# A change to a kernel

A Trainium2 kernel in Tile. Each change is traced through the code before it is run; then its result is given, and at the end why.

## The inputs

From the reference program:

~~~python
D_MODEL = 1024
BATCH = 1
SEQ = 256
DEPTH = 2
HEAD_DIM = 64
D_MIX = D_MODEL
N_HEADS_A = 4
N_HEADS_B = 4
N_HEADS_C = D_MIX // HEAD_DIM - N_HEADS_A - N_HEADS_B
ROPE_DIM = HEAD_DIM // 4
ROPE_THETA = 500000.0
MOBA_BLOCK = 256
MOBA_TOPK = 3
DSA_TOPK = 256
IDX_HEADS = 8
IDX_DIM = 64
Q_BLOCK = 128
D_FF = 2816
N_MOD = 9
RMS_EPS = 1e-6
NEG = -1e30
SPLIT_SIZES = (N_HEADS_A * HEAD_DIM, N_HEADS_A * HEAD_DIM, N_HEADS_A * HEAD_DIM,
               N_HEADS_B * HEAD_DIM, N_HEADS_B * HEAD_DIM, N_HEADS_B * HEAD_DIM,
               IDX_HEADS * IDX_DIM, IDX_DIM, IDX_HEADS,
               N_HEADS_C * HEAD_DIM, N_HEADS_C * HEAD_DIM, N_HEADS_C * HEAD_DIM)
D_IN = sum(SPLIT_SIZES)
DEPTH_2 = 4
N_MIXERS = 3
N_A = (DEPTH_2 + 2) // 3
N_B = (DEPTH_2 + 1) // 3
N_C = DEPTH_2 // 3
EPS = 1e-6
CONV_W = 4
N_MEM = 256
M_D_INNER = 2 * D_MODEL
M_HEAD_DIM = 64
M_HEADS = M_D_INNER // M_HEAD_DIM
M_GROUPS = 8
M_STATE = 128
M_IN = M_D_INNER + M_CONV_DIM + M_HEADS
def setup_inputs(seed=0):
    out = dict(first_inputs(seed))
    for name, value in second_inputs(seed + 1).items():
        if name != "x":
            out[name + "_2"] = value
    return out
def setup_inputs(seed=0):
    import zlib
    import numpy as np
    out = dict(_drawn_inputs(seed))
    spreads = {}
    factors = {'qk_g': 8.0,
     'out_g': 3.321,
     'ln_xattn_2': 8.0,
     'ln_mem_2': 8.0,
     'ln_ffn_2': 2.743,
     'm_conv_b_2': 6.522,
     'm_d_2': 4.96,
     'm_norm_w_2': 3.453,
     'h_lower_bounds_2': 8.0,
     'h_norm_w_2': 7.475,
     'g_a_log_2': 2.693,
     'g_norm_w_2': 8.0,
     'f_conv_b_2': 8.0}
    for name, (base, spread) in spreads.items():
        noise = np.random.default_rng([zlib.crc32(name.encode()), seed]).standard_normal(out[name].shape)
        drawn = base * np.exp(spread * noise) if base else spread * noise
        out[name] = __import__('jax').numpy.asarray(drawn.astype(out[name].dtype))
    for name, factor in factors.items():
        out[name] = (out[name] * factor).astype(out[name].dtype)
    return out
~~~

## The kernel

This version passes the check below. Parts that the changes do not touch are left out, as marked.

~~~python
from contextlib import ExitStack, contextmanager
import numpy as np
import concourse.bass as bass
import concourse.tile as tile
from concourse import mybir
F32 = mybir.dt.float32
F32R = mybir.dt.float32r
BF16 = mybir.dt.bfloat16
AF = mybir.ActivationFunctionType
OP = mybir.AluOpType
AX = mybir.AxisListType
PSUM = bass.MemoryType.PSUM
P = 128
T = 256
D = 1024
KC = D // P
FF = 2816
DEPTH = 2
DEPTH2 = 4
EPS = 1e-6
BIG = -1e30
COLS = [
    ("ln_mem", 32), ("norm_g", 48), ("b_ada", 144), ("out_g", 16),
    ("ln_mix", 32), ("ln_xattn", 32), ("ln_ffn", 32), ("final", 8),
    ("m_conv_w", 256), ("m_conv_b", 64), ("m_dt_bias", 2), ("m_a_log", 2), ("m_d", 32),
    ("m_norm_w", 32), ("h_lb", 32), ("h_norm_w", 1), ("g_conv_w", 128), ("g_a_log", 1),
    ("g_dt_bias", 1), ("g_norm_w", 1), ("f_conv_w", 264), ("f_conv_b", 88),
]
NMEM = 32
COFF, NCOL = {}, 0
for _n, _w in COLS:
    COFF[_n] = NCOL
    NCOL += _w
CONSTS = ["ident", "upper", "lstrict", "ntri", "tri64", "ctri64", "block64", "supper"]
# ... lines 35 to 37 left out
    same = (r // 64) == (c // 64)
# ... lines 39 to 56 left out
def _prepare(i):
    i = {k: np.ascontiguousarray(np.asarray(v)) for k, v in i.items()}
    def cols(a):
        return a.reshape(-1, P).T
    def pad(a):
        out = np.zeros((a.shape[0], P), a.dtype)
        out[:, : a.shape[1]] = a
        return out.T
    def pad32(a):
        out = np.zeros((a.shape[0], P), a.dtype)
        out[:, 32 : 32 + a.shape[1]] = a
        return out.T
    def up(w, order=None):
        lead, n = w.shape[:-2], w.shape[-1]
        w = w.reshape(-1, KC, P, n // P, P)
        if order is not None:
            w = w[:, :, :, order]
        nb = w.shape[3]
        w = w.reshape(-1, KC, P, nb // 2, 2 * P).transpose(0, 3, 2, 1, 4)
        return np.ascontiguousarray(w).reshape(*lead, nb // 2, P, KC * 2 * P)
    def down(w):
        lead, k = w.shape[:-2], w.shape[-2]
        w = w.reshape(-1, k // 256, 2, P, D).transpose(0, 1, 3, 2, 4)
        return np.ascontiguousarray(w).reshape(*lead, k // 256, P, 2 * D)
    def wide(w):
        lead, n = w.shape[:-2], w.shape[-1]
        w = w.reshape(-1, 2, 4, P, n).transpose(0, 1, 3, 2, 4)
        return np.ascontiguousarray(w).reshape(*lead, 2, P, 4 * n)
    def flat(w):
        lead, n = w.shape[:-2], w.shape[-1]
        w = w.reshape(-1, KC, P, n).transpose(0, 2, 1, 3)
        return np.ascontiguousarray(w).reshape(*lead, P, KC * n)
# ... lines 89 to 122 left out
    order = [b for g in range(8) for b in (16 + 2 * g, 17 + 2 * g, 32 + g, 40 + g, 2 * g, 2 * g + 1)]
    o["min"] = up(w[..., : 48 * P], order)
    o["mdt"] = flat(pad128(w[..., 48 * P :]))
    o["mout"] = down(i["m_out_w_2"])
# ... lines 127 to 135 left out
    o["gab"] = flat(pad128(np.concatenate([w[..., 6144:6160], z16, w[..., 6160:6176]], axis=-1)))
    o["gout"] = down(i["g_out_w_2"])
    w = i["f_up_2"]
    o["fg"], o["fu"], o["fd"] = up(w[..., :FF]), up(w[..., FF:]), down(i["f_down_2"])
    return o
def _shape_like(prepared):
    return {k: v.shape for k, v in prepared.items()}
class Normed:
    def __init__(self, net, e, sums, cols=False, out=None):
        self.net, self.e, self.sums, self.cols, self.out, self.r, self.then = net, e, sums, cols, out, None, None
    def finish(self):
        self.r = self.net.rstd(self.sums, self.cols, self.out)
        if self.then is not None:
            self.then()
class Net:
    def __init__(self, tc, a, out):
        self.tc, self.nc, self.a, self.out = tc, tc.nc, a, out
        self.es = ExitStack()
        pool = lambda name, bufs, **k: self.es.enter_context(tc.tile_pool(name=name, bufs=bufs, **k))
# ... lines 155 to 157 left out
        self.hp = pool("act", 1)
        self.tp = None
        self.ps = pool("ps", 2, space=PSUM)
        self.dp = pool("dram", 1, space=bass.MemoryType.DRAM)
        self.side = []
        self.pieces, self.share, self.first, self.r0 = 2, 0, False, None
        self.chain, self.linked = False, None
        self.table, self.used, self.loaded = None, [], None
# ... lines 166 to 168 left out
    def phase(self, name):
        before = self.tp
        with self.tc.tile_pool(name=self.name(name), bufs=2, reuse_waits="tile") as p:
            self.tp = p
            yield
        self.tp = before
    def name(self, s):
        self.n += 1
        return f"{s}{self.n}"
    def t(self, shape, tag, dtype=F32, bufs=None, pool=None):
        pool = pool or self.tp
        k = {} if bufs is None else {"bufs": bufs}
        return pool.tile(list(shape), dtype, tag=tag, name=self.name(tag), **k)
    def bank(self, tag, bufs):
        return self.ps.tile([P, 512], F32, tag=tag, name=self.name(tag), bufs=bufs)
    def acc_bank(self):
        return self.bank("acc", 4)
    def up_bank(self):
        return self.bank("up", 2)
    def ms_bank(self):
        return self.bank("ms", 2)
    def col(self, name, k=0, w=1):
        o = COFF[name] + k
        return self.cols[:, o : o + w]
    def split(self, src, hi, lo, engine=None):
        a = self.nc.scalar.activation(hi, src, AF.Copy)
        return a, (engine or self.nc.vector).tensor_tensor(lo, src, hi.bitcast(F32), op=OP.subtract)
    def slab(self, src, n=2048):
# ... lines 197 to 202 left out
        for k in range(0, n, m):
            if self.first:
                self.nc.sync.dma_start(w[:, k : k + m], src[:, k : k + m])
            e = self.nc.gpsimd if n - k <= self.share * m else self.nc.vector
            s = self.split(w[:, k : k + m], hi[:, k : k + m], lo[:, k : k + m], e)
            if self.slabs == 2:
# ... lines 209 to 212 left out
    def up_slab(self, src):
        h, l = self.slab(src)
        return h.rearrange("p (k n) -> p k n", k=KC), l.rearrange("p (k n) -> p k n", k=KC)
    def down_slab(self, src):
        h, l = self.slab(src)
        return h.rearrange("p (k n) -> p k n", k=2), l.rearrange("p (k n) -> p k n", k=2)
    def mm(self, out, lhsT, rhs, start, stop):
        self.link(self.nc.tensor.matmul(out, lhsT=lhsT, rhs=rhs, start=start, stop=stop, skip_group_check=True))
    def link(self, ins):
        if self.chain:
            self.after(ins, self.linked)
        self.linked = ins
    @contextmanager
    def chained(self):
        before, self.chain = self.chain, True
        yield
        self.chain = before
    def mm3(self, out, a, b, start, stop):
        self.mm(out, a[0], b[0], start, False)
        self.mm(out, a[0], b[1], False, False)
        self.mm(out, a[1], b[0], False, stop)
    def transpose(self, out, src, n=P):
        self.link(self.nc.tensor.transpose(out, src, self.ident[:n, :n]))
    def rsqrt(self, out, src, scale):
        self.act(out, src, AF.Ln, bias=self.eps, scale=scale)
        self.act(out, out, AF.Exp, scale=-0.5)
    def newton(self, r, src, scale, n):
        nc = self.nc
        v, w = self.t([P, n], "nwv"), self.t([P, n], "nww")
        nc.vector.tensor_scalar(v, src, scale, EPS, op0=OP.mult, op1=OP.add)
        nc.vector.tensor_tensor(w, r, r, op=OP.mult)
        nc.vector.tensor_tensor(w, w, v, op=OP.mult)
        nc.vector.tensor_scalar(w, w, -0.5, 1.5, op0=OP.mult, op1=OP.add)
        nc.vector.tensor_tensor(r, r, w, op=OP.mult)
    def after(self, ins, before):
        if before is not None:
            self.tc.add_manual_dep(
                ins.ins, before.ins.name,
                mybir.DependencyInfo(mybir.DependencyClass.NoSync, mybir.DependencyReason.DATA), reason="order",
            )
        return ins
    def act(self, out, src, func, **k):
        name = "silu_and_others" if func == AF.Silu else "natural_log_exp_and_others"
        if name != self.table:
            self.loaded = self.nc.scalar.preload_act_table_set(name)
            for ins in self.used:
                self.after(self.loaded, ins)
            self.table, self.used = name, []
        self.used.append(self.after(self.nc.scalar.activation(out, src, func, **k), self.loaded))
    def silu(self, out, src, bias=0.0):
        self.act(out, src, AF.Silu, bias=bias)
    def load_cols(self):
        k = COFF["ln_mem"] + NMEM
        self.nc.sync.dma_start(self.cols[:, k:], self.a["cols"][:, k:])
    def load_first(self):
        self.cols = self.cp.tile([P, NCOL], F32, name="cols")
        k = COFF["ln_mem"] + NMEM
        self.nc.sync.dma_start(self.cols[:, :k], self.a["cols"][:, :k])
    def tables(self):
        self.x = None
        self.memr, self.memr_tile = None, self.cp.tile([P, T + 2], F32, name="memr")
        self.keys = [self.dp.tile([P, KC * T], F32, name=f"memk{i}") for i in range(DEPTH2)]
        self.values = [self.dp.tile([P, 2 * D], F32, name=f"memv{i}") for i in range(DEPTH2)]
    def load_x(self):
        self.x = self.cp.tile([P, KC, T], F32, name="xT")
        self.nc.sync.dma_start(self.x, self.a["xT"].rearrange("p (k t) -> p k t", k=KC))
    def start_consts(self):
        nc, c = self.nc, self.cp
        self.ones = c.tile([P, P], F32, name="ones")
        nc.vector.memset(self.ones, 1.0)
        self.nones = c.tile([P, P], F32, name="nones")
        nc.vector.memset(self.nones, -1.0)
        self.eps = c.tile([P, 1], F32, name="eps")
        nc.vector.memset(self.eps, EPS)
        self.one = c.tile([P, 1], F32, name="one")
        nc.vector.memset(self.one, 1.0)
        self.silu_c = None
        self.mod = c.tile([P, DEPTH, 72], F32, name="mod")
        self.modA = c.tile([P, DEPTH, 3, 8], F32, name="modA")
        self.modG = c.tile([P, DEPTH, 3, 8], F32, name="modG")
    def load_consts(self):
        nc, a, c = self.nc, self.a, self.cp
        nk = len(CONSTS) * P
        k = c.tile([P, nk + 64], F32, name="consts")
# ... lines 297 to 300 left out
        self.qkg = c.tile([P, DEPTH, 4, 64], F32, name="qkg")
        nc.sync.dma_start(self.qkg, a["qkg"].rearrange("p (l k d) -> p l k d", l=DEPTH, k=4))
        self.identb = c.tile([P, P], BF16, name="identb")
        nc.vector.tensor_copy(self.identb, self.ident)
        self.causb = c.tile([P, P], BF16, name="causb")
# ... lines 306 to 308 left out
        self.strictb = c.tile([P, P], BF16, name="strictb")
# ... lines 310 to 346 left out
    def run_side(self, n=1):
        for _ in range(n):
            if self.side:
                self.ada_slab(*self.side.pop(0))
    def need(self, l, chunk):
        while any(s[0] == l and s[1] // 4 == chunk for s in self.side):
            self.run_side()
    def mod_cols(self, l, i):
        nc = self.nc
        self.need(l, 3 * i)
        self.need(l, 3 * i + 1)
        m = self.mod[:, l].rearrange("p (i j n) -> p i j n", i=3, j=3)
        A = self.modA[:, l, i]
        nc.vector.scalar_tensor_tensor(
            A, m[:, i, 1], 1.0, self.col("norm_g", (l * 3 + i) * 8, 8), op0=OP.add, op1=OP.mult
        )
        return A, m[:, i, 0]
    def mod_gate(self, l, i, f):
        self.need(l, 3 * i + 2)
        m = self.mod[:, l].rearrange("p (i j n) -> p i j n", i=3, j=3)
        if f == 1.0:
            return m[:, i, 2]
        G = self.modG[:, l, i]
        self.nc.vector.tensor_scalar(G, m[:, i, 2], f, None, op0=OP.mult)
        return G
# ... lines 372 to 386 left out
    def sums_of(self, x):
        q = None
        for b in range(4):
            q = self.square_sums(b, x, q)
        return q
    def rstd(self, parts, cols=False, r=None):
        n = T + 2 if cols else T
        ss = self.ms_bank()[:, :n]
        for k, v in enumerate(parts):
            self.mm(ss[:, :T], self.ones, v, k == 0, k == 2)
        if cols:
            for t in range(2):
                for k, v in enumerate(parts):
                    self.mm(ss[:, T + t : T + t + 1], v[:, t * P : (t + 1) * P], self.ones[:, :1], False, k == 2)
        r = (self.t([P, T + 2], "nr", pool=self.hp) if r is None else r)[:, :n]
        self.rsqrt(r, ss, 1.0 / D)
        return r
# ... lines 404 to 419 left out
    def norm(self, gain, cols=False):
        e = [self.t([P, KC, T], "h" + k, F32R, pool=self.hp) for k in "hl"]
        return Normed(self, e, self.parts_of(self.x, gain, *e), cols)
    def norm_shift(self, gain, shift):
        nc, x = self.nc, self.x
        self.ep = self.tc.tile_pool(name=self.name("early"), bufs=1, side="right", reuse_waits="tile")
# ... lines 426 to 431 left out
        def rest():
            for n in range(KC):
                y = self.t([P, T], "hy", pool=self.hp, bufs=2)
                z = self.t([P, T], "hz")
                (nc.gpsimd if n % 3 else nc.vector).tensor_tensor(z, x[:, n], e.r, op=OP.mult)
                nc.scalar.activation(y, z, AF.Identity, bias=shift[:, n : n + 1], scale=gain[:, n : n + 1])
                self.split(y, h[0][:, n], h[1][:, n])
# ... lines 439 to 444 left out
    def early_done(self):
        self.ep.__exit__(None, None, None)
    def scale(self, out, ps, r):
        n = out.shape[1]
        self.nc.vector.tensor_tensor(
            out, ps.rearrange("p (b t) -> p b t", b=n), r[:, :T].unsqueeze(1).to_broadcast([P, n, T]), op=OP.mult
        )
    def project(self, src, n, tag, bufs=2, bank=None):
        w = self.up_slab(src)
        ps = (bank or self.up_bank)()
        self.up_pair([ps[:, :T], ps[:, T:]], w, n)
        y = self.t([P, 2, T], tag, bufs=bufs)
        self.scale(y, ps, n.r)
        return y
    def accs(self):
        b = [self.acc_bank() for _ in range(4)]
        return [b[n // 2][:, (n % 2) * T : (n % 2 + 1) * T] for n in range(8)]
    def down_step(self, acc, w, j, g, first, last, banks=range(4)):
        for n in [2 * b + k for b in banks for k in range(2)]:
            c = slice(n * P, (n + 1) * P)
            self.mm3(acc[n], (w[0][:, j, c], w[1][:, j, c]), g, first and n % 2 == 0, last)
    def down_pair(self, acc, w, g, first, last):
        for banks in [range(b, b + 1) for b in range(4)] if last else [range(4)]:
            for j in range(2):
                self.down_step(acc, w, j, g(j), first and j == 0, last and j == 1, banks)
    def up_block(self, out, w, j, h, first, last=True):
        c = slice(j * P, (j + 1) * P)
        for k in range(KC):
            self.mm3(out, (w[0][:, k, c], w[1][:, k, c]), (h[0][:, k], h[1][:, k]), first and k == 0, last and k == KC - 1)
# ... lines 474 to 490 left out
    def split_act(self, g, tag="g"):
        hi = self.t([P, T], tag + "h", F32R)
        lo = self.t([P, T], tag + "l", F32R)
        self.split(g, hi, lo)
        return hi, lo
    def residual(self, acc, gate=None):
        for n in range(8):
            if gate is None:
                self.nc.vector.tensor_tensor(self.x[:, n], acc[n], self.x[:, n], op=OP.add)
            else:
                self.nc.vector.scalar_tensor_tensor(
                    self.x[:, n], acc[n], gate[:, n : n + 1], self.x[:, n], op0=OP.mult, op1=OP.add
                )
# ... lines 504 to 506 left out
        def step(s, g):
            w = self.down_slab(down[s])
            self.down_pair(acc, w, lambda j: [x[:, j * T : (j + 1) * T] for x in g], s == 0, s == ns - 1)
# ... lines 510 to 554 left out
        acc = self.glu(part, a["w2"][l, i], lambda s: self.run_side(1 + s % 2))
        self.residual(acc, self.mod_gate(l, 2 * i, 0.5))
    def proj_tokens(self, name, l, n, h):
        return self.proj_tokens_from(self.a[name][l], n, h)
    def proj_tokens_from(self, src, n, h):
        ps = [self.up_bank()[:, :n] for _ in range(2)]
        for q in range(2):
            self.proj_half(ps, src, n, h, q)
        return ps
    def proj_half(self, ps, src, n, h, q):
        w = self.slab(src[q], 4 * n)
        wh, wl = (v.rearrange("p (k n) -> p k n", k=4) for v in w)
        for t in range(2):
            c = slice(t * P, (t + 1) * P)
            for k in range(4):
                kk = 4 * q + k
                self.mm3(ps[t], (h[0][:, kk, c], h[1][:, kk, c]), (wh[:, k], wl[:, k]), kk == 0, kk == KC - 1)
# ... lines 572 to 584 left out
    def tok_slab(self, l, n, h, out):
        ps = self.up_bank()
        self.proj_pair(ps, self.up_slab(self.a["wtok"][l, n]), h)
        self.nc.scalar.activation(out, ps.rearrange("p (t n) -> p t n", t=2), AF.Copy)
# ... lines 589 to 724 left out
    def head_norm(self, bank, l, p, oh, ol):
        nc = self.nc
        ps = bank[:, :T]
        sq = self.t([P, 2, T], "nsq", pool=self.hp, bufs=2)[:, 0]
        nc.scalar.activation(sq, ps, AF.Square)
        ss = bank[:, T:]
        self.mm(ss, self.block64, sq, False, True)
        r = self.t([P, T], "rstd", pool=self.hp, bufs=2)
        self.rsqrt(r, ss, 1.0 / 64)
        y = self.t([P, T], "hy", pool=self.hp, bufs=2)
        nc.vector.scalar_tensor_tensor(y, ps, self.col("out_g", l * 8 + p), r, op0=OP.mult, op1=OP.mult)
        self.split(y, oh[:, p], ol[:, p])
# ... lines 737 to 797 left out
    def mem_load(self):
        m = self.t([P, KC, T], "mem", bufs=1)
        src = self.a["memT"].rearrange("p (k t) -> p k t", k=KC)
        for k in range(0, KC, 2):
            self.nc.sync.dma_start(m[:, k : k + 2], src[:, k : k + 2])
        return m
# ... lines 804 to 826 left out
    def proj_pair(self, ps, w, h):
        for t in range(2):
            c = slice(t * P, (t + 1) * P)
            for k in range(KC):
                self.mm3(
                    ps[:, t * T : (t + 1) * T], (h[0][:, k, c], h[1][:, k, c]), (w[0][:, k], w[1][:, k]),
                    t == 0 and k == 0, k == KC - 1,
                )
# ... lines 835 to 846 left out
            def go(*hs):
                for h in hs:
                    next(heads[h], None)
# ... lines 850 to 852 left out
            def down(s, j):
                self.down_step(acc, w[s], j, (oh[:, 2 * s + j], ol[:, 2 * s + j]), s == 0 and j == 0, False)
# ... lines 855 to 880 left out
        ps = self.up_bank()
# ... lines 882 to 931 left out
    def softplus(self, out, v, bias, n, tag):
        nc = self.nc
        e = self.t([P, T], tag)[:n]
        nc.scalar.activation(out, v, AF.Identity, bias=bias)
        nc.scalar.activation(e, out, AF.Abs)
        self.act(e, e, AF.Exp, scale=-1.0)
        self.act(e, e, AF.Ln, bias=self.one[:n])
        nc.vector.scalar_tensor_tensor(out, out, 0.0, e, op0=OP.max, op1=OP.add)
    def mamba(self, i):
# ... lines 941 to 944 left out
        ps = self.up_bank()[:, :T]
# ... lines 946 to 968 left out
        at = self.t([32, T], "mat", bufs=1)
        nc.vector.tensor_scalar(at[:, :P], sm[:32, 128:256], -1.0, None, op0=OP.mult)
        nc.vector.tensor_copy(at[:, P:], sm[:32, 256:384])
        ad = self.dp.tile([32, T], F32, name=self.name("mad"))
# ... lines 973 to 992 left out
    def out_proj(self, w, gh, gl, n, gate=None):
        acc = self.accs()
        for s in range(n):
            ws = self.down_slab(w[s])
            self.down_pair(acc, ws, lambda j: (gh[:, 2 * s + j], gl[:, 2 * s + j]), s == 0, s == n - 1)
        self.residual(acc, gate)
    def mamba_project(self, ia, g, k, n):
        y = self.project(self.a["min"][ia, 3 * g + k], n, ("mps", "mps", "mz")[k], bank=(self.up_bank, self.acc_bank)[k % 2])
        if k == 2:
            return y
        blks = ((2 * g, 2 * g + 1), (16 + g, 24 + g))[k]
        v, y = y, self.t([P, 2, T], ("mx", "mbc")[k])
        for b in range(2):
            self.conv(
                v[:, b], "m_conv_w", ia * 128, 4, 32, blks[b], y[:, b], self.col("m_conv_b", ia * 32 + blks[b])
            )
        return y
    def mamba_group(self, ia, g, v, tail, dk, ns, ad, mask, yh, yl):
# ... lines 1011 to 1014 left out
        for y in v:
            self.silu(y, y)
        tr = self.ms_bank()
        for t in range(2):
            for b in range(2):
# ... lines 1020 to 1025 left out
        )
        cb = self.ms_bank()
        self.mm(cb[:, 0:256], bc[:, 0, 0:P], bc[:, 1], True, True)
        self.mm(cb[:, 256:384], bc[:, 0, P:], bc[:, 1, P:], False, True)
# ... lines 1030 to 1033 left out
        y = self.t([P, 2, T], "my")
        yp = self.acc_bank()
        ms = []
        for k in range(4):
            hd = 4 * g + k
            m = self.t([P, 384], "mm", bufs=4)
            nc.vector.tensor_scalar(m[:, :T], d[:, k], ns[:, 0, hd : hd + 1], 0.0, op0=OP.add, op1=OP.min)
            nc.vector.tensor_scalar(m[:, T:], d[:, k, P:], ns[:, 1, hd : hd + 1], 0.0, op0=OP.add, op1=OP.min)
            self.act(m, m, AF.Exp)
            nc.vector.tensor_tensor(m, m, cbs, op=OP.mult)
# ... lines 1044 to 1059 left out
        def finish():
            ss = self.ms_bank()[:, :T]
            self.mm(ss, self.ones, sq[:, 0], True, True)
            r = self.t([P, T], "rstd", pool=self.hp, bufs=2)
            self.rsqrt(r, ss, 1.0 / 256)
            for b in range(2):
                f = self.t([P, T], "hy", pool=self.hp, bufs=2)
                k = 2 * g + b
                nc.vector.scalar_tensor_tensor(
                    f, y[:, b], self.col("m_norm_w", ia * 16 + k), r, op0=OP.mult, op1=OP.mult
                )
                self.split(f, yh[:, k], yl[:, k])
        yield finish
    def hgrn(self, i):
# ... lines 1074 to 1076 left out
        mx = self.t([P, 8], "lbm", bufs=1)
        nc.vector.tensor_tensor(mx, lbs[:, 0], lbs[:, 1], op=OP.max)
        for l in range(2, DEPTH2):
            nc.vector.tensor_tensor(mx, mx, lbs[:, l], op=OP.max)
        le = self.t([P, DEPTH2, 8], "lbe", bufs=1)
        nc.vector.tensor_tensor(le, lbs, mx.unsqueeze(1).to_broadcast([P, DEPTH2, 8]), op=OP.subtract)
# ... lines 1083 to 1110 left out
    def hgrn_pair(self, p, n, lb, ln1, v, zeroed, yh, yl):
# ... lines 1112 to 1116 left out
        self.act(e, f, AF.Exp, scale=-1.0)
        nc.gpsimd.tensor_scalar(e, e, 1e35, 0.0, op0=OP.min, op1=OP.max)
        n1, n2 = self.t([P, 512], "hn1"), self.t([P, 512], "hn2")
        for j in range(2):
# ... lines 1121 to 1125 left out
        nc.vector.scalar_tensor_tensor(u, f, -1.0, n2, op0=OP.mult, op1=OP.subtract)
        tr = self.ms_bank()
        for b in range(4):
            self.transpose(tr[:, b * P : (b + 1) * P], n1[:, b * P : (b + 1) * P])
        lt = self.t([P, 512], "hlt")
        nc.scalar.activation(lt, tr, AF.Copy)
        gc = self.acc_bank()
        for b in range(4):
            c = slice(b * P, (b + 1) * P)
# ... lines 1135 to 1153 left out
        self.silu(gs, gs)
        tr = self.ms_bank()
        for b in range(4):
            self.transpose(tr[:, b * P : (b + 1) * P], kc[:, b * P : (b + 1) * P])
        kt = self.t([P, 2, 2, P], "hkt")
        nc.vector.tensor_copy(kt, tr.rearrange("p (h t k) -> p h t k", h=2, t=2))
        am = self.acc_bank()
        kf, ks, qs = (zeroed[:, 1 + k] for k in range(3))
        half = lambda x, k: x.rearrange("p (c z s) -> p c z s", z=2, s=32)[:, :, k]
        nc.vector.tensor_copy(half(kf, 0), half(kc, 0))
        nc.vector.tensor_copy(half(ks, 1), half(kc, 1))
        nc.vector.tensor_copy(half(qs, 1), half(qc, 1))
        for b in range(4):
            c = slice(b * P, (b + 1) * P)
            self.mm(am[:, c], kf[:, c], qc[:, c], b == 0, False)
            self.mm(am[:, c], ks[:, c], qs[:, c], False, True)
        att = zeroed[:, 0].rearrange("p (h t s) -> p h t s", h=2, t=2)
        mask = self.tri64.bitcast(mybir.dt.uint32)
        for b in range(4):
            nc.vector.copy_predicated(att[:, b // 2, b % 2], mask, am[:, b * P : (b + 1) * P])
        o = self.acc_bank()
        for j in range(2):
            hd = 2 * p + j
            for t in range(2):
                self.mm(
                    o[:, j * T + t * P : j * T + (t + 1) * P], v[:, t, hd * P : (hd + 1) * P], att[:, j, t],
                    j == 0 and t == 0, False,
                )
        st = None
        for c in range(3):
            rows = slice(64 * (c % 2), 64 * (c % 2) + 64)
            up = self.acc_bank()[:, :256].rearrange("p (h v) -> p h v", h=2)
            for j in range(2):
                hd = 2 * p + j
# ... lines 1188 to 1200 left out
        nc.scalar.activation(sq, o, AF.Square)
        ss = self.ms_bank()
        self.mm(ss, self.ones, sq, True, True)
        rs = self.t([P, 512], "hrs")
# ... lines 1205 to 1210 left out
    def gdn(self, i):
        nc, a = self.nc, self.a
        h = self.norm(self.col("ln_mix", 8 * i, 8))
        d = {
# ... lines 1215 to 1219 left out
            "rec": self.dp.tile([8, P, 8, P], F32, name="grec"),
        }
        self.pieces = 4
        with self.chained(), self.phase("gvalues"):
            self.gp = self.tp
            vt, z = {}, {}
            keys = [self.gdn_key(n, h, d) for n in range(8)]
            values = [self.gdn_value(n, h, vt, z) for n in range(16)]
            half = self.gdn_halves(keys, values)
            with self.phase("gkeys"):
                self.share = 1
                gates = self.gdn_gates(h, d)
                turns = {1: [gates], 4: [gates], 5: [gates]}
                for n in range(0, 8, 2):
                    for k, g in ((6, n), (6, n + 1), (8, n), (9, n + 1)):
                        turns.setdefault(2 * n + k, []).append(keys[g])
                for k in range(22):
                    next(half)
                    for g in turns.get(k, []):
                        next(g, None)
            self.share = 2
            with self.phase("gsolve"):
                for k, _ in enumerate(self.gdn_solve(d)):
                    if k % 2:
                        next(half)
            with self.phase("gcombine"):
                for r in range(2):
                    for k in range(5):
                        for q in self.gdn_combine_groups(d, r, k):
                            next(q)
                        if k % 2 == 0:
                            next(half)
            with self.phase("gheads"):
                acc, y = None, {}
                heads = [self.gdn_head(n, vt, z, d, y) for n in range(16)]
                w = None
                for k in range(40):
                    for n in range(max(0, (k - 4) // 2), min(15, k // 2) + 1):
                        next(heads[n], None)
                    if k < 8:
                        if k > 2:
                            next(half, None)
                    else:
                        n, q = divmod(k - 8, 2)
                        if k == 8:
                            acc = self.accs()
                        if q == 0 and n % 2 == 0:
                            w = self.down_slab(a["gout"][0, n // 2])
                        self.down_step(acc, w, n % 2, y[n], n == 0, n == 15, range(2 * q, 2 * q + 2))
                self.residual(acc)
        self.pieces, self.share = 2, 0
    def gdn_halves(self, keys, values):
        turned = []
        for g in (keys, values):
            for n in range(0, len(g), 2):
                a, b = g[n : n + 2]
                next(a)
                yield
                next(a)
                yield
                next(b)
                for x in turned:
                    next(x, None)
                yield
                next(b)
                next(a)
                next(b)
                turned = [a, b] if g is values else []
                yield
        for x in turned:
            next(x, None)
        yield
    def gdn_project(self, src, h):
        w = self.up_slab(src)
        ps = self.up_bank()
        if h.r is None:
            self.up_pair([ps[:, :T], ps[:, T:]], w, h)
            yield
        else:
            self.up_block(ps[:, :T], w, 0, h.e, True)
            yield
            self.up_block(ps[:, T:], w, 1, h.e, False)
        y = self.t([P, 2, T], "gpr", pool=self.gp)
        self.scale(y, ps, h.r)
        return y
    def gdn_gates(self, h, d):
        nc = self.nc
        w = [x.rearrange("p (k n) -> p k n", k=KC) for x in self.slab(self.a["gab"][0], KC * P)]
        ps = self.up_bank()[:, :T]
        self.up_block(ps, w, 0, h.e, True)
        gb = self.t([48, T], "ggb", bufs=1)
# ... lines 1311 to 1316 left out
        self.act(e, e, AF.Ln, bias=self.one[32:48])
        nc.vector.scalar_tensor_tensor(g, g, 0.0, e, op0=OP.max, op1=OP.add)
        na = self.t([48, 1], "gna", bufs=1)[32:]
        self.act(na, self.col("g_a_log")[32:48], AF.Exp)
        nc.vector.tensor_scalar(g, g, na, -1.0, op0=OP.mult, op1=OP.mult)
        yield
        tr = self.ms_bank()
        for t in range(2):
            self.transpose(tr[:, 48 * t : 48 * t + 48], gb[:, t * P : (t + 1) * P], 48)
# ... lines 1326 to 1328 left out
        self.act(beta, gk[:, :, 0:16], AF.Exp, scale=-1.0)
        nc.vector.tensor_scalar(beta, beta, 1e35, 1.0, op0=OP.min, op1=OP.add)
        nc.vector.reciprocal(beta, beta)
        yield
        sm = self.ms_bank()
        self.mm(sm[:, 0:16], self.lstrict, gt[:, 0], True, True)
        self.mm(sm[:, 16:32], self.upper, gt[:, 1], False, True)
# ... lines 1336 to 1338 left out
    def gdn_key(self, n, h, d):
# ... lines 1340 to 1348 left out
        yield
        ss = self.ms_bank()
        self.mm(ss, self.ones, sq.rearrange("p b t -> p (b t)"), True, True)
        r = self.t([P, 512], "grs", bufs=1)
# ... lines 1353 to 1366 left out
        rec = self.t([P, 8, P], "grec")
        kk = self.acc_bank()
        for t in range(2):
            self.mm(kk[:, t * T : (t + 1) * T], kq[:, t, 0], kq[:, t].rearrange("p b s -> p (b s)"), t == 0, True)
        k4 = kk.rearrange("p (t b s) -> p t b s", t=2, b=2)
        dp = self.acc_bank()
        self.mm(dp, self.lstrict, gm.rearrange("p j t s -> p (j t s)"), True, False)
        for k in range(4):
            self.mm(dp[:, k * P : (k + 1) * P], self.causb, self.identb, False, k == 3)
        ep = self.acc_bank()[:, :T]
        self.mm(ep, self.ones, gm[:, :, 1], True, True)
        tr = self.ms_bank()
        self.transpose(tr[:, :P], kq[:, 0, 0])
        km = self.t([P, 2, P], "gkm", bufs=1)
# ... lines 1381 to 1393 left out
        nc.gpsimd.tensor_tensor(
            rec[:, 0:4].rearrange("p (j t) s -> p j t s", j=2), dc, km.unsqueeze(1).to_broadcast([P, 2, 2, P]), op=OP.mult
        )
        nc.gpsimd.tensor_tensor(rec[:, 4:6], ec, kq[:, 1, 1].unsqueeze(1).to_broadcast([P, 2, P]), op=OP.mult)
        nc.sync.dma_start(d["rec"][n], rec)
    def gdn_solve(self, d):
        nc = self.nc
        u, y = (self.t([P, 32, 32], "g" + k, bufs=1) for k in "uy")
        yf = y.rearrange("p c r -> p (c r)")
        nc.gpsimd.memset(yf, 0.0)
        nc.gpsimd.memset(yf[:, 0:1024:33], 1.0)
        blocks = [slice(32 * b, 32 * b + 32) for b in range(4)]
        for b in blocks:
            nc.vector.transpose(u[b], d["pt"][b, :, b].rearrange("r n c -> r c n"))
        yield
        cut = 23
        for j in range(31, 0, -1):
            for k, (e, c0, c1) in enumerate(((nc.vector, max(j, cut), 32), (nc.gpsimd, j, cut))):
                n = c1 - c0
                if n > 0:
                    sh = [P, n, j]
                    m = self.t([P, 256], f"gyt{k}", bufs=1)[:, : n * j].rearrange("p (c r) -> p c r", c=n)
                    e.tensor_tensor(
                        m, u[:, j : j + 1, 0:j].to_broadcast(sh), y[:, c0:c1, j : j + 1].to_broadcast(sh), op=OP.mult
                    )
                    e.tensor_tensor(y[:, c0:c1, 0:j], y[:, c0:c1, 0:j], m, op=OP.subtract)
            yield
        for b in blocks:
            nc.vector.transpose(d["pt"][b, :, b].rearrange("r n c -> r c n"), y[b])
        yield
    def gdn_combine_groups(self, d, r, k):
        if k == 0:
            self.groups = [self.gdn_combine(d, 4 * r + q) for q in range(4)]
        return self.groups
    def gdn_combine(self, d, q):
        nc, pt = self.nc, d["pt"]
        blk = lambda b: slice(32 * b, 32 * b + 32)
        n4 = slice(4 * q, 4 * q + 4)
        w = self.acc_bank()
        for n in range(4):
            self.transpose(w[:, n * P : (n + 1) * P], pt[:, 4 * q + n])
        at = self.t([P, 4, P], "gat", bufs=4)
        nc.scalar.activation(at, w.rearrange("p (n s) -> p n s", n=4), AF.Copy)
        yield
        w4 = lambda k: w[:, k * P : (k + 1) * P].rearrange("p (n c) -> p n c", n=4)
        w8 = lambda k: w[:, k * T : (k + 1) * T].rearrange("p (n c) -> p n c", n=4)
        qs = self.t([P, 4, 32], "gqs", bufs=4)
        pairs = [(blk(2 * z), blk(2 * z + 1)) for z in range(2)]
        for ri, rj in pairs:
            for n in range(4):
                self.mm(w4(0)[rj, n], pt[ri, 4 * q + n, rj], at[ri, n, ri], True, True)
        for _, rj in pairs:
            nc.scalar.activation(qs[rj], w4(0)[rj], AF.Copy)
        yield
        for z, (ri, rj) in enumerate(pairs):
            for n in range(4):
                self.mm(w4(1)[ri, n], qs[rj, n], pt[rj, 4 * q + n, rj], True, True)
                if z == 0:
                    self.mm(w4(2)[rj, n], pt[rj, 4 * q + n, rj], qs[rj, n], True, True)
        for z, (ri, rj) in enumerate(pairs):
            nc.vector.tensor_scalar(pt[ri, n4, rj], w4(1)[ri], -1.0, None, op0=OP.mult)
            if z == 0:
                nc.vector.tensor_scalar(at[rj, :, ri], w4(2)[rj], -1.0, None, op0=OP.mult)
        yield
        lo, up = slice(0, 64), slice(64, 128)
        q2 = self.t([P, 4, 64], "gq2", bufs=4)
        for n in range(4):
            self.mm(w8(0)[up, n], pt[lo, 4 * q + n, up], at[lo, n, lo], True, True)
        nc.scalar.activation(q2[up], w8(0)[up], AF.Copy)
        yield
        for n in range(4):
            self.mm(w8(1)[lo, n], q2[up, n], pt[up, 4 * q + n, up], True, True)
        nc.vector.tensor_scalar(pt[lo, n4, up], w8(1)[lo], -1.0, None, op0=OP.mult)
        yield
    def gdn_value(self, n, h, vt, zs):
        nc = self.nc
        y = yield from self.gdn_project(self.a["gin"][0, 8 + n], h)
        v = self.t([P, T], "gv", pool=self.gp)
        self.conv(y[:, 0], "g_conv_w", 0, 4, 32, 16 + n, v)
        yield
        self.silu(v, v)
        z = self.t([P, T], "gz", bufs=15, pool=self.gp)
        self.silu(z, y[:, 1])
        yield
        tr = self.ms_bank()[:, :T]
        for t in range(2):
            self.transpose(tr[:, t * P : (t + 1) * P], v[:, t * P : (t + 1) * P])
        x = self.t([P, 2, P], "gvt", bufs=14, pool=self.gp)
        nc.scalar.activation(x, tr.rearrange("p (t s) -> p t s", t=2), AF.Copy)
        vt[n], zs[n] = x, z
    def gdn_head(self, n, vts, zs, d, out):
        nc = self.nc
        if n % 2 == 0:
            rec = self.t([P, 8, P], "grec")
            nc.sync.dma_start(rec, d["rec"][n // 2])
            d["now"] = rec
        rec, vt = d["now"], vts[n]
        att, q1 = rec[:, 2 * (n % 2) : 2 * (n % 2) + 2], rec[:, 4 + n % 2]
        k1, k0 = rec[:, 6], rec[:, 7]
        beta = lambda t: d["beta"][:, t, n : n + 1]
        b = self.acc_bank() if n < 2 else (self.ms_bank, self.up_bank)[n % 2]()
        x0, s1, ks, x1 = (b[:, k * P : (k + 1) * P] for k in range(4))
        o, ss = b[:, :T], b[:, T:]
        vn = [self.t([P, P], f"gvn{t}") for t in range(2)]
        ve = self.t([P, P], "gve")
        self.mm(x0, d["pt"][:, 2 * n], vt[:, 0], True, True)
        nc.vector.tensor_scalar(ve, x0, d["bend"][:, n : n + 1], None, op0=OP.mult)
        nc.scalar.activation(vn[0], x0, AF.Copy, scale=beta(0))
        yield
        self.mm(s1, k0, ve, False, True)
        self.mm(o[:, :P], vn[0], att[:, 0], True, False)
        st = self.t([P, P], "gst")
        nc.scalar.activation(st, s1, AF.Copy)
        yield
        self.mm(ks, k1, st, False, True)
        self.mm(o[:, P:], st, q1, False, False)
        vp = self.t([P, P], "gvp")
        nc.vector.scalar_tensor_tensor(vp, ks, d["eg"][:, 16 + n : 17 + n], vt[:, 1], op0=OP.mult, op1=OP.add)
        yield
        self.mm(x1, d["pt"][:, 2 * n + 1], vp, False, True)
        nc.scalar.activation(vn[1], x1, AF.Copy, scale=beta(1))
        yield
        self.mm(o[:, P:], vn[1], att[:, 1], False, True)
        sq = self.t([P, 2, T], "nsq", pool=self.hp, bufs=2)[:, 0]
        nc.scalar.activation(sq, o, AF.Square)
        yield
        self.mm(ss, self.ones, sq, True, True)
        r = self.t([P, T], "rstd", pool=self.hp, bufs=2)
        self.rsqrt(r, ss, 1.0 / P)
        y = self.t([P, T], "hy", pool=self.hp, bufs=2)
        nc.vector.scalar_tensor_tensor(y, o, self.col("g_norm_w"), r, op0=OP.mult, op1=OP.mult)
        nc.gpsimd.tensor_tensor(y, y, zs[n], op=OP.mult)
        out[n] = [self.t([P, T], "gy" + k, F32R, bufs=3) for k in "hl"]
        self.split(y, *out[n])
    def conv(self, ps, name, k0, width, nblk, blk, out, bias=None):
        nc = self.nc
        w = lambda j: self.col(name, k0 + j * nblk + blk)
        if bias is None:
            nc.scalar.activation(out, ps, AF.Copy, scale=w(width - 1))
        else:
            nc.scalar.activation(out, ps, AF.Identity, bias=bias, scale=w(width - 1))
        for j in range(1, width):
            nc.vector.scalar_tensor_tensor(
                out[:, j:], ps[:, : T - j], w(width - 1 - j), out[:, j:], op0=OP.mult, op1=OP.add
            )
    def conv_glu(self, i, more=False):
        a = self.a
        n = self.norm(self.col("ln_ffn", 8 * i, 8))
        def part(s, g):
            gate = self.project(a["fg"][i, s], n, "fgs")
            up = self.project(a["fu"][i, s], n, "fus")
            s1 = self.t([P, 2, T], "s1")
            for j in range(2):
                blk = 2 * s + j
                self.conv(gate[:, j], "f_conv_w", i * 66, 3, 22, blk, s1[:, j], self.col("f_conv_b", i * 22 + blk))
            self.silu(s1, s1)
            self.nc.vector.tensor_tensor(g, up, s1, op=OP.mult)
        kv = self.kv(i + 1) if more else iter(())
        def side(s):
            if s >= 2:
                next(kv, None)
        self.residual(self.glu(part, a["fd"][i], side))
    def final(self):
        nc, q = self.nc, None
# ... lines 1558 to 1568 left out
    def store(self, y):
        self.nc.sync.dma_start(self.out.rearrange("p (k t) -> p k t", k=KC), y)
    def run(self, stages):
# ... lines 1572 to 1576 left out
        def kv(n):
            self.load_first()
            m = self.mem_load() if mem else None
            for i in range(n if mem else 0):
                yield from self.kv(i, m)
            yield
        if not first:
            with self.phase("start"):
                self.start(kv(1))
        if first:
            with self.tc.tile_pool(name="ada", bufs=1) as self.ap:
                self.side = [(s[1], k) for s in stages if s[0] == "ada" for k in range(8 * s[2], min(8 * s[2] + 8, 36))]
                first = [s for s in first if s[0] != "ada"]
                for k, s in enumerate(first):
                    with self.phase(s[0]):
                        if k == 0:
                            self.start(kv(3))
# ... lines 1594 to 1597 left out
        for s in second:
            with self.phase(s[0]):
                if s[0] == "xa":
                    self.cross(s[1])
                elif s[0] == "cf":
                    self.conv_glu(s[1], s[1] == 2 and ("xa", s[1] + 1) in stages)
                elif s[0] == "mix":
                    getattr(self, ("mamba", "hgrn", "gdn")[s[1] % 3])(s[1])
# ... lines 1606 to 1610 left out
STAGES = [("ada", l, g) for l in range(DEPTH) for g in range(5)]
STAGES += [s for l in range(DEPTH) for s in (("ffn", l, 0), ("att", l), ("ffn", l, 1))]
STAGES += [("mem",)] + [s for i in range(DEPTH2) for s in (("mix", i), ("xa", i), ("cf", i))] + [("final",)]
def kernel(**inputs):
# ... lines 1615 to 1618 left out
    aps = {
        k: nc.dram_tensor(k, v.shape, mybir.dt.from_np(v.dtype), kind="ExternalInput").ap() for k, v in arrays.items()
    }
    out = nc.dram_tensor("out_0_dram", (P, KC * T), F32, kind="ExternalOutput").ap()
    with tile.TileContext(nc) as tc:
        Net(tc, aps, out).run(STAGES)
    r = run_bass_kernel_spmd(nc, [arrays], core_ids=[0])
# ... lines 1626 to 1628 left out
~~~

## The check

Each version is built for the chip and then run in the instruction-level simulator with its race detector on. The run must end, and the outputs must be finite and agree with the reference within bounds. A version can fail by a data race, a semaphore race, a deadlock, NaN or inf, wrong values, a read of memory that it has not written, or a refusal by the build. The simulator fills memory that was never written with NaN and refuses most reads of bytes that still belong to an earlier tile. Tile gives a tile its slot at its first write; tiles of one tag take their slots in the order in which the code first writes them, while other ready work may be reordered; a deadlock over slots is found when the kernel is built.

## Change 1, to the kernel above

~~~diff
--- before.py
+++ after.py
@@ -14,6 +14,7 @@
 T = 256
 D = 1024
 KC = D // P
+GDN_LATE = 6
 FF = 2816
 DEPTH = 2
 DEPTH2 = 4
@@ -1237,36 +1238,40 @@
                     next(half)
                     for g in turns.get(k, []):
                         next(g, None)
-            self.share = 2
+            self.share = 3
             with self.phase("gsolve"):
                 for k, _ in enumerate(self.gdn_solve(d)):
                     if k % 2:
                         next(half)
+                for _ in range(GDN_LATE):
+                    next(half)
+            self.share = 1
             with self.phase("gcombine"):
-                for r in range(2):
-                    for k in range(5):
-                        for q in self.gdn_combine_groups(d, r, k):
-                            next(q)
-                        if k % 2 == 0:
-                            next(half)
-            with self.phase("gheads"):
-                acc, y = None, {}
-                heads = [self.gdn_head(n, vt, z, d, y) for n in range(16)]
-                w = None
-                for k in range(40):
-                    for n in range(max(0, (k - 4) // 2), min(15, k // 2) + 1):
-                        next(heads[n], None)
-                    if k < 8:
-                        if k > 2:
-                            next(half, None)
-                    else:
-                        n, q = divmod(k - 8, 2)
-                        if k == 8:
-                            acc = self.accs()
-                        if q == 0 and n % 2 == 0:
-                            w = self.down_slab(a["gout"][0, n // 2])
-                        self.down_step(acc, w, n % 2, y[n], n == 0, n == 15, range(2 * q, 2 * q + 2))
-                self.residual(acc)
+                pool = self.tp
+                groups = [self.gdn_combine(d, q, pool) for q in range(8)]
+                for _ in range(5):
+                    for q in groups[:4]:
+                        next(q)
+                    next(half, None)
+                for _ in half:
+                    pass
+                with self.phase("gheads"):
+                    acc, w, y = None, None, {}
+                    heads = [self.gdn_head(n, vt, z, d, y) for n in range(16)]
+                    for k in range(39):
+                        for n in range(max(0, (k - 4) // 2), min(15, k // 2) + 1):
+                            next(heads[n], None)
+                        if k < 5:
+                            for q in groups[4:]:
+                                next(q)
+                        if k >= 7:
+                            n, q = divmod(k - 7, 2)
+                            if k == 7:
+                                acc = self.accs()
+                            if q == 0 and n % 2 == 0:
+                                w = self.down_slab(a["gout"][0, n // 2])
+                            self.down_step(acc, w, n % 2, y[n], n == 0, n == 15, range(2 * q, 2 * q + 2))
+                    self.residual(acc)
         self.pieces, self.share = 2, 0
     def gdn_halves(self, keys, values):
         turned = []
@@ -1406,7 +1411,7 @@
         for b in blocks:
             nc.vector.transpose(u[b], d["pt"][b, :, b].rearrange("r n c -> r c n"))
         yield
-        cut = 23
+        cut = 20
         for j in range(31, 0, -1):
             for k, (e, c0, c1) in enumerate(((nc.vector, max(j, cut), 32), (nc.gpsimd, j, cut))):
                 n = c1 - c0
@@ -1421,23 +1426,19 @@
         for b in blocks:
             nc.vector.transpose(d["pt"][b, :, b].rearrange("r n c -> r c n"), y[b])
         yield
-    def gdn_combine_groups(self, d, r, k):
-        if k == 0:
-            self.groups = [self.gdn_combine(d, 4 * r + q) for q in range(4)]
-        return self.groups
-    def gdn_combine(self, d, q):
+    def gdn_combine(self, d, q, pool):
         nc, pt = self.nc, d["pt"]
         blk = lambda b: slice(32 * b, 32 * b + 32)
         n4 = slice(4 * q, 4 * q + 4)
         w = self.acc_bank()
         for n in range(4):
             self.transpose(w[:, n * P : (n + 1) * P], pt[:, 4 * q + n])
-        at = self.t([P, 4, P], "gat", bufs=4)
+        at = self.t([P, 4, P], "gat", bufs=4, pool=pool)
         nc.scalar.activation(at, w.rearrange("p (n s) -> p n s", n=4), AF.Copy)
         yield
         w4 = lambda k: w[:, k * P : (k + 1) * P].rearrange("p (n c) -> p n c", n=4)
         w8 = lambda k: w[:, k * T : (k + 1) * T].rearrange("p (n c) -> p n c", n=4)
-        qs = self.t([P, 4, 32], "gqs", bufs=4)
+        qs = self.t([P, 4, 32], "gqs", bufs=4, pool=pool)
         pairs = [(blk(2 * z), blk(2 * z + 1)) for z in range(2)]
         for ri, rj in pairs:
             for n in range(4):
@@ -1456,7 +1457,7 @@
                 nc.vector.tensor_scalar(at[rj, :, ri], w4(2)[rj], -1.0, None, op0=OP.mult)
         yield
         lo, up = slice(0, 64), slice(64, 128)
-        q2 = self.t([P, 4, 64], "gq2", bufs=4)
+        q2 = self.t([P, 4, 64], "gq2", bufs=4, pool=pool)
         for n in range(4):
             self.mm(w8(0)[up, n], pt[lo, 4 * q + n, up], at[lo, n, lo], True, True)
         nc.scalar.activation(q2[up], w8(0)[up], AF.Copy)
@@ -1491,7 +1492,7 @@
         att, q1 = rec[:, 2 * (n % 2) : 2 * (n % 2) + 2], rec[:, 4 + n % 2]
         k1, k0 = rec[:, 6], rec[:, 7]
         beta = lambda t: d["beta"][:, t, n : n + 1]
-        b = self.acc_bank() if n < 2 else (self.ms_bank, self.up_bank)[n % 2]()
+        b = (self.ms_bank, self.up_bank)[n % 2]()
         x0, s1, ks, x1 = (b[:, k * P : (k + 1) * P] for k in range(4))
         o, ss = b[:, :T], b[:, T:]
         vn = [self.t([P, P], f"gvn{t}") for t in range(2)]
~~~

### Trace

1. Hunks, in order.
 - `GDN_LATE = 6`: a new module constant.
 - `self.share` becomes 3 for gsolve and 1 from gcombine on, which decides which engine does each `slab` subtract.
 - gsolve calls `next(half)` six more times.
 - gcombine runs `groups[:4]`, calls `next(half, None)` five times, then drains `half`. gheads is now nested inside it, `groups[4:]` run at k = 0..4, and `down_step` starts at k = 7 of 39.
 - `cut` goes from 23 to 20: tags `gyt0`, `gyt1`.
 - `gdn_combine` takes `pool`: tags `gat`, `gqs`, `gq2`, four slots each.
 - `gdn_head`: the bank of heads 0 and 1 moves from tag `acc` (4) to `ms` (2) and `up` (2).
 - Tags `gz` (`bufs=15`) and `gvt` (`bufs=14`) are not in the diff.

2. Share. `e = self.nc.gpsimd if n - k <= self.share * m else self.nc.vector`: if `pieces` = 4 gives m = n/4, share 3 puts pieces 1, 2 and 3 on GpSimd. Lines of `slab` are left out, so m is not fully visible. The operands are `hi`, `lo` and `w`; none is in PSUM, from which the Trainium skill bars GpSimd, and the passing code already sent pieces of the same tiles to GpSimd. This affects speed only.

3. `cut` = 20. `gyt0` needs n*j columns with n = 32 - max(j, 20). j = 31: 31. j = 21: 11*21 = 231. j = 20: 12*20 = 240. j = 1: 12. The tile has 256, so it fits. `gyt1` has n = 20 - j, with a maximum of 10*10 = 100. The two ranges c0..c1 are disjoint and cover j..31. Closed.

4. Does the count of `half` hold? `gdn_halves` yields 4 times per pair: 4 key pairs give 16, 8 value pairs give 32, and the final yield makes 49. Passing code: 22 in gkeys; gsolve yields 1 + 31 + 1 = 33 times with 16 odd k, giving 38; gcombine adds 2*3, giving 44; gheads k = 3..7 adds 5, giving 49. New code: 22 + 16 + 6 = 44, plus 5 = 49, and the drain only finishes the generator. No StopIteration escapes from the bare `next(half)`. The count closes, but all 49 parts now precede every head.

5. What do the last parts write? A value's steps are: first block; second block plus `scale` and `conv`; `self.silu(v, v)` with the write of `z`; the transposes with the copy into `x`. For the pair 14, 15 the third steps (`next(a)`, `next(b)` before `turned = [a, b]`) fall in part 48, and the fourth steps in part 49. In the passing code part 48 is run at k = 6 and part 49 at k = 7. Head 0 has six steps, at k = 0..5; its last step, reading `zs[0]`, was therefore written before part 48. Heads 0 and 1 had also made their last reads of `vt` (third step, k = 2 and k = 4) before part 49.

6. Is there a slot for `z[15]` in the new order? `z = self.t([P, T], "gz", bufs=15, pool=self.gp)` is made for n = 0..15, sixteen tiles in fifteen slots. z[0]..z[14] fill them. z[15] needs one of them released. The first reader of any z is `nc.gpsimd.tensor_tensor(y, y, zs[n], op=OP.mult)` in a head's last step, so the write of z[15] waits for some head's product, such as head 0's.

7. Could the scheduler lift head 0 over the write of z[15]? Head 0's product needs `y`, which needs `self.rsqrt(r, ss, 1.0 / P)`, whose first call is `self.act(out, src, AF.Ln, ...)`. The table at that moment is "silu_and_others", set by the last silus, since the combine groups and the earlier head steps use plain `nc.scalar.activation` with `AF.Copy` or `AF.Square`, which do not change `self.table`. So `act` emits a preload, and `for ins in self.used: self.after(self.loaded, ins)` places it after every silu in `used`, among them the silu that writes z[15]. The Ln is placed after that preload by `self.after(..., self.loaded)`. The cycle is: z[15] silu -> release of a z -> a head's product -> Ln -> preload -> z[15] silu. Every head's Ln comes after that preload or a later one, so no other head can free a slot either. These are explicit dependencies, so no reordering helps.

8. A second place: `gvt`, `bufs=14`. x of value 14 and x of value 15 need two of the fourteen slots back. They are read only by heads: `vt[:, 0]` in step one, `vt[:, 1]` in `vp` of step three. The two `tr = self.ms_bank()` tiles of values 14 and 15 stay held until their copies into `x` run, and `ms` has two slots. Head 0 now takes `b = (self.ms_bank, self.up_bank)[n % 2]()`, that is `ms`, and its first matmul x0 needs a slot after both `tr` tiles. So tr(14) waits for a `gvt` slot. Head 1 uses `up`, but its matmuls are chained on TensorE after head 0's x0 through `self.link`, inside `self.chained()`. No head can free `gvt`, so this is a second cycle. The old acc bank for n < 2 would have avoided this one in isolation, yet not the cycle of step 7.

9. Remaining places. Heads read `d["pt"][:, 2 * n]`; groups 4..7 rewrite blocks 16..31 and finish at k = 4, while head 8, the first reader of block 16, starts at k = 16. Closed by code order and Tile's dependencies. Groups 4..7 hold four acc banks until k = 4 and `self.accs()` comes at k = 7. `y[n]` is written at k = 2n + 5 and first read at k = 2n + 7; the last trip k = 38 gives n = 15, q = 1. `gy` with three slots keeps pace. Closed.

10. Space. Keeping the combine pool open beside gheads adds `gat` 8 KiB, `gqs` 2 KiB and `gq2` 4 KiB per partition, 14 KiB. The other pools' totals cannot be formed from the printed lines, so a refusal for space stays possible but unsupported.

11. Weighing. The cycles of steps 7 and 8 are certain on every schedule: one rests on fifteen `gz` slots plus the table order, the other on fourteen `gvt` slots plus two `ms` banks. Draining `half` before the first head removed the interleaving that those slot counts relied on. A space refusal is only possible, and no race or wrong value comes before. The forecast is that the build finds a slot deadlock.

Verdict before the run: it deadlocks (chance of passing: 4 in 100).

### Result

The version deadlocked.

~~~text
DeadlockException: Deadlock detected!
Tile grec3266_27088 (needed by I-27089, InstDMACopy from kernel.py::1489) is waiting for a slot of tag 'grec' of pool 'gheads3205' (bufs=2); all of that tag's slots are held by grec3206_26782, grec3236_26975.
Tile gz3200_26747 (needed by I-26748, InstActivation from kernel.py::262) is waiting for a slot of tag 'gz' of pool 'gvalues2826' (bufs=15); all of that tag's slots are held by gz2987_25294, gz2988_25297, gz3027_25527, gz3028_25530, gz3053_25703, gz3054_25706, gz3086_25900, gz3087_25903, gz3120_26100, gz3121_26103, gz3146_26280, gz3147_26283, gz3164_26432, gz3165_26435, gz3199_26744.
Tile gvt3202_26772 (needed by I-26773, InstActivation from kernel.py::1483) is waiting for a slot of tag 'gvt' of pool 'gvalues2826' (bufs=14); all of that tag's slots are held by gvt3020_25481, gvt3022_25486, gvt3046_25658, gvt3048_25663, gvt3077_25849, gvt3079_25854, gvt3111_26049, gvt3113_26054, gvt3141_26241, gvt3143_26246, gvt3159_26393, gvt3161_26398, gvt3190_26681, gvt3192_26686.
Tile wh3340_27431 (needed by I-27433, InstActivation from kernel.py::195) is waiting for a slot of tag 'wh' of pool 'ws' (bufs=3); all of that tag's slots are held by wh3262_27059, wh3288_27183, wh3314_27307.
Tile ms3207_26784 (needed by I-26788, InstMatmult from kernel.py::221) is waiting for a slot of tag 'ms' of pool 'ps' (bufs=2); all of that tag's slots are held by ms3201_26769, ms3203_26774.
Tile w3417_27801 (needed by I-27802, InstDMACopy from kernel.py::200) is waiting for a slot of tag 'w' of pool 'wf' (bufs=3); all of that tag's slots are held by w3339_27429, w3365_27553, w3391_27677.
If the tiles on a line above must be live at the same time, raise bufs= for their tag or give some of them another tag.
  line 1624, in kernel: with tile.TileContext(nc) as tc:
~~~

## Trying a fix

Steps 6 to 8 found this: gz3200 is z[15] against `bufs=15`, gvt3202 is x of value 14 against `bufs=14`, and ms3207 is head 0's bank behind ms3201 and ms3203. A repair can hold z[15], x[14] and x[15] without any head's release.

~~~diff
--- before.py
+++ after.py
@@ -1474,5 +1474,5 @@
         yield
         self.silu(v, v)
-        z = self.t([P, T], "gz", bufs=15, pool=self.gp)
+        z = self.t([P, T], "gz", bufs=15, pool=self.gp) if n < 15 else y[:, 1]
         self.silu(z, y[:, 1])
         yield
@@ -1480,5 +1480,5 @@
         for t in range(2):
             self.transpose(tr[:, t * P : (t + 1) * P], v[:, t * P : (t + 1) * P])
-        x = self.t([P, 2, P], "gvt", bufs=14, pool=self.gp)
+        x = self.t([P, 2, P], "gvt", bufs=14, pool=self.gp) if n < 14 else v.rearrange("p (t s) -> p t s", t=2)
         nc.scalar.activation(x, tr.rearrange("p (t s) -> p t s", t=2), AF.Copy)
         vt[n], zs[n] = x, z
~~~

z[15] stays in the last `gpr` tile, and x[14] and x[15] overwrite the last two `gv` tiles after their transposes. No later value needs those slots, so heads wait for nothing of their own, and the pools gain no bytes. The in-place silu is elementwise, as for `v`. The main remaining risk is the 14 KiB combine pool kept open beside gheads, a total that printed lines cannot settle. Chance of passing: 80 in 100.

The patched version passed the check.

The run confirms both hunks together; neither was run alone, and the patched version was not run on a chip. It cures the fault: z[15], x[14] and x[15] no longer need a slot that only a head can free, and no order is added. The drain before the heads and the nesting of gheads in gcombine stay. The price is that one `gpr` slot and both `gv` slots stay held until the last heads read them. The space doubt is settled for this version, which fits.

## Why change 1 failed

The rule that decides the case is the slot rule of the check, which the message repeats: a tile waits while all slots of its tag are held. A wait is harmless only if its release does not itself depend on the waiting write, whether through data, through other slots or banks, or through manual order.

Before the change the code order protected these lines. Heads 0 and 1 had read `vt` by k = 4 and head 0's product ran at k = 5, ahead of parts 48 and 49 at k = 6 and 7. Their banks came from `acc`, away from the `ms` slots of the last two transposes.

On a chip. The build stops while the instructions are being ordered, so no program exists and nothing reaches a chip.

On a chip. The build stops while the instructions are being ordered, so no program exists and nothing reaches a chip.

The trace in hindsight. The forecast was right, and steps 6 to 8 decided it. The message shows the slot waits of both cycles; the manual order that closes the cycle of step 7 is read from `act`, and the message does not print it.

Step 8 errs in "The old acc bank for n < 2 would have avoided this one in isolation". It would only have replaced the wait on `ms`. Head 0 would hold an `acc` bank while `groups[4:]` ask for four at k = 0: five against four slots. The matmuls of k = 1 and 2, and with them the read of `vt[:, 1]` for `vp`, are chained behind, so `gvt` stays held (not run).

The part counts, 49 in both orders, recount correctly. Step 2 rested on left-out lines of `slab`. Step 10's open doubt about space is settled for the patched version: it keeps the combine pool open beside gheads and adds no tile bytes to the failing version.

To carry over. When a producer loop is moved wholly ahead of its consumers, compare each tag's `bufs` with the number of tiles now live at once, and follow what the freeing reader itself waits for, including banks and manual order dependencies.
